# A change to a kernel

A Trainium2 kernel in raw Bass. Each change is traced through the code before it is run; then its result is given, and at the end why.

## The inputs

From the reference program:

~~~python
D_MODEL = 1024
BATCH = 1
SEQ = 256
DEPTH = 2
PLE_DIM = 256
SC_WIDTH = 512
SC_CONV = 3
GLA_HEADS = 4
GLA_DK = 64
GLA_DV = 128
GLA_GATE_RANK = 16
GLA_TAU = 16.0
GLA_CHUNK = 64
MLA_HEADS = 4
MLA_NOPE = 128
MLA_ROPE = 64
MLA_V = 128
MLA_Q_RANK = 256
MLA_KV_RANK = 128
ROPE_THETA = 10000.0
Q_BLOCK = 128
N_GROUPS = 8
EXPERTS_PER_GROUP = 8
N_EXPERTS = N_GROUPS * EXPERTS_PER_GROUP
TOP_K = 2
EXPERT_HIDDEN = 256
MOE_BLOCK = 128
DN_ALPHA = (2 * DEPTH) ** 0.25
DN_BETA = (8 * DEPTH) ** -0.25
LN_EPS = 1e-5
RMS_EPS = 1e-6
GLA_QK = GLA_HEADS * GLA_DK
GLA_VW = GLA_HEADS * GLA_DV
MLA_QK = MLA_NOPE + MLA_ROPE
MLA_VW = MLA_HEADS * MLA_V
IN_SPLIT_SIZES = (SC_WIDTH, SC_WIDTH, SC_WIDTH,
                  GLA_QK, GLA_QK, GLA_VW, GLA_GATE_RANK, GLA_VW,
                  MLA_Q_RANK, MLA_KV_RANK, MLA_ROPE,
                  D_MODEL, D_MODEL, D_MODEL)
BR_WIDTH = SC_WIDTH + GLA_VW + MLA_VW
kernel_name = "hybrid_conv_gla_mla_hmoe_deepnorm"
~~~

The reference program's inputs, by name, type and shape:

~~~text
x: float32 [1, 256, 1024]
p: float32 [2, 1, 256, 256]
positions: int32 [1, 256]
ln0_g: float32 [1024]
ln0_b: float32 [1024]
w_in: float32 [2, 1024, 6608]
w_conv: float32 [2, 3, 512]
w_gla_gate: float32 [2, 16, 256]
b_gla_gate: float32 [2, 256]
gla_norm_g: float32 [2, 128]
mla_q_norm_g: float32 [2, 256]
mla_kv_norm_g: float32 [2, 128]
w_uq: float32 [2, 256, 768]
w_ukv: float32 [2, 128, 1024]
w_br: float32 [2, 1536, 1024]
w_o: float32 [2, 1024, 1024]
ln1_g: float32 [2, 1024]
ln1_b: float32 [2, 1024]
w_grp: float32 [2, 1024, 8]
b_grp: float32 [2, 8]
w_exp: float32 [2, 1024, 8, 8]
b_exp: float32 [2, 8, 8]
w_gate: float32 [2, 64, 1024, 256]
w_up: float32 [2, 64, 1024, 256]
w_down: float32 [2, 64, 256, 1024]
ln2_g: float32 [2, 1024]
ln2_b: float32 [2, 1024]
w_ple_gate: float32 [2, 1024, 1024]
b_ple_gate: float32 [2, 1024]
w_ple_up: float32 [2, 256, 1024]
ln3_g: float32 [2, 1024]
ln3_b: float32 [2, 1024]
~~~

## The kernel

This version passes the check below. Parts that the changes do not touch are left out, as marked.

~~~python
from contextlib import ExitStack
import numpy as np
import concourse.bass as bass
from concourse import mybir
F32 = mybir.dt.float32
I32 = mybir.dt.int32
U32 = mybir.dt.uint32
ALU = mybir.AluOpType
ACT = mybir.ActivationFunctionType
AX = mybir.AxisListType
D, SEQ, DEPTH, PLE = 1024, 256, 2, 256
T, K = SEQ // 128, D // 128
# ... lines 13 to 15 left out
NG, EPG, NE, HID = 8, 8, 64, 256
# ... lines 17 to 19 left out
NLG = NG + NE
# ... lines 21 to 27 left out
C_GATE = C_LAT + LAT
RING = 12
SLOT = 2048
GROUPS = NE // 4
OVER = 16
ALLG = GROUPS + OVER // 4
ROUND = 2
# ... lines 35 to 38 left out
BROW = {"a": 0, "b": 1, "c": 2}
# ... lines 40 to 55 left out
UNITS += ["wo_0", "wo_1", "wo_2", "wo_3", "ln1"]
MOE0 = len(UNITS)
MOE_UNITS = ALLG * 12
# ... lines 59 to 61 left out
OVERG = OVER // 4
MID = GROUPS // 2
SIG, MERGED, EARLY, LATE, XSLOT = RING + 1, RING, RING + 2, RING + 8, RING + 9
SLOTS = RING + 10
def plan():
    order, last, landings, over_landings, layers = list(range(RING)), {}, {}, {}, []
    last[order[-1]], landings[order[-1]] = 0, 1
    for L in range(DEPTH):
# ... lines 70 to 74 left out
        for s in range(ALLG):
# ... lines 76 to 79 left out
            last[i] = None
        for q, slot in enumerate(slots):
            prev.append(last.get(slot))
            last[slot] = 1 + L * PER_LAYER + q
            table = over_landings if MOE0 + 12 * MID <= q < MOE0 + 12 * (MID + OVERG) else landings
            table[slot] = table.get(slot, 0) + 1
            land.append(landings.get(slot, 0))
            over.append(over_landings.get(slot, 0))
        carried = order[-1]
        order = [r[4], r[5], r[11], r[0], r[1], r[2], r[3], r[6], r[7], r[8], r[9], r[10]]
        layers.append(dict(slots=slots, prev=prev, land=land, over=over, carried=carried))
    return layers
# ... lines 92 to 98 stand in the diff
    ctx = ExitStack()
    with ctx:
        def sb(name, shape, dt=F32):
            return ctx.enter_context(nc.sbuf_tensor(name, shape, dt))
        def sem(name):
            return ctx.enter_context(nc.semaphore(name))
        ring = sb("ring", [128, RING, SLOT])
        x = sb("x", [128, T, D])
        xT = sb("xT", [128, K, SEQ])
        ident = sb("ident", [128, 128])
        gmask = sb("gmask", [128, 128], I32)
        smask = sb("smask", [128, 128])
        tri = sb("tri", [128, 128])
        ones = sb("ones", [128, 128])
        iota = sb("iota", [128, NE])
# ... lines 114 to 116 left out
        pads = sb("pads", [128, 2560])
# ... lines 118 to 135 left out
        S = sb("scratch", [128, NS])
# ... lines 137 to 203 left out
        NR = 4 * (ALLG + 1)
        rankx = v2(area(T * NR), T, NR)
        wx = v2(area(T * NR), T, NR)
        nov = v2(area(NE), NE)
        cum = v2(area(NE), NE)
        ov = v2(area(4 * OVER), 4, OVER)
        cnt = v2(area(NE), NE)
# ... lines 211 to 216 left out
        PwT = pads[:, 1792:2048]
        Psel = [pads[:, 2048 + 256 * i:2304 + 256 * i].rearrange("p (t n) -> p t n", t=T) for i in range(2)]
        lg = pads[:, 1024:1168].rearrange("p (t n) -> p t n", t=T)
        rt = pads[:, 1168:1296].rearrange("p (t n) -> p t n", t=T)
        asg = pads[:, 1296:1424].rearrange("p (t n) -> p t n", t=T)
        alpha_ident = pads[:, 1424:1552]
        big = [pads[:, 1024 * i:1024 * i + 1024].rearrange("p (a b) -> p a b", a=OVER) for i in range(2)]
        oe = sb("oe", [128, OVER + 1], I32)
# ... lines 225 to 230 left out
        full = [sem(f"job_full{p}") for p in range(4)]
        free = [sem(f"job_free{p}") for p in range(4)]
        landed = [sem(f"landed{i}") for i in range(SLOTS)]
        over_landed = [sem(f"over_landed{i}") for i in range(SLOTS)]
        ring_free = sem("ring_free")
        x_ready = sem("x_ready")
        small = sem("small_loads")
        pre = [sem("first_x0"), sem("first_x1")]
        pre_pos, pre_vec = sem("first_positions"), sem("first_vec")
        ln0_full, lnT_ready, xfinal = sem("ln0_full"), sem("lnT_ready"), sem("x_final")
        inv_ready, pads_zero = sem("inv_ready"), sem("pads_zero")
        consts, ident_ready = sem("consts"), sem("ident_ready")
        dve_chain, act_chain = sem("dve_chain"), sem("act_chain")
        pool_chain = sem("pool_chain")
        ev = {n: sem(n) for n in (
            "lat_squares lat_normed kr_ready zabs_ready lnz_ready "
            "bcum_ready exps_ready gla_in_ready ktF_ready qr_ready "
            "ya_ready max0_ready exp0_ready "
            "soft0_ready max1_ready exp1_ready soft1_ready o_squares "
            "xp_ready gmax_ready gexp_ready dtop_ready etop_ready asg_ready over_ready table_ready "
            "alpha_ready acc_begun cs_ready ang_ready").split()}
        sig_used, pgs_sig = sem("sig_used"), sem("ple_sigmoid")
        P_ready, gathered, xg_a, xg_d = sem("P_ready"), sem("gathered"), sem("xg_by_act"), sem("xg_by_dve")
        pwt_full, pwt_ready = sem("pwt_full"), sem("pwt_ready")
        h_full, silu_ready, h_ready = sem("h_full"), sem("silu_ready"), sem("h_ready")
        ht_full, ht_ready = sem("ht_full"), sem("ht_ready")
        y_full, y_ready = sem("y_full"), sem("y_ready")
        combined = sem("combined")
# ... lines 259 to 265 stand in the diff
            n = JOBS.index(name)
            return n % 4, len([j for j in JOBS[n % 4:n:4] if j != "none"])
        def pair(name):
            p = job(name)[0]
            return ps[:, 2 * p:2 * p + 2, :].rearrange("p a b -> p (a b)")
        def half(name, i):
            return ps[:, 2 * job(name)[0] + i, :]
        def wait_full(eng, name, L):
            p, i = job(name)
            eng.wait_ge(full[p], L * JOBS_OF[p] + (i + 1))
        def wait_free(eng, name, L):
            p, i = job(name)
            eng.wait_ge(free[p], L * JOBS_OF[p] + (i + 1))
# ... lines 279 to 290 left out
        def unit(name, L):
            return slot_ap(PLAN[L]["slots"][unit_pos(name)])
        def wait_unit(eng, name, L):
            q = unit_pos(name)
            eng.wait_ge(landed[PLAN[L]["slots"][q]], 16 * PLAN[L]["land"][q])
# ... lines 296 to 300 left out
        def once(eng, name, L):
            eng.wait_ge(ev[name], L + 1)
# ... lines 303 to 307 left out
            def link(self, ins):
                self.c += 1
                ins.then_inc(self.s, 1)
                self.eng.wait_ge(self.s, self.base + self.c)
        def xT_turn(L, rnd, t):
            return 6 * L + 2 * rnd + t + 1
        def power(L, what, t=0):
            return {"ln0": 1 + t, "lat": 3 + 8 * L, "o": 4 + 8 * L, "ln1": 5 + 8 * L + t, "ln2": 7 + 8 * L + t,
# ... lines 316 to 318 left out
        def _(sp):
# ... lines 320 to 322 left out
            def wait_slot(q, L):
# ... lines 324 to 326 left out
                elif slot == XSLOT:
                    once(sp, "xp_ready", L)
                    once(sp, "acc_begun", L)
# ... lines 330 to 336 left out
            def w_rows(w, L, r0, nk, c0, nc_):
                return w[L:L + 1, r0:r0 + 128 * nk, c0:c0 + nc_].rearrange("l (k p) n -> p (l k) n", p=128)
            def rows_unit(q, L, w, r0, nk, c0, nc_):
                dst = slot_ap(PLAN[L]["slots"][q])[:, 0:nk * nc_].rearrange("p (k n) -> p k n", k=nk)
                issue(q, L, w_rows(w, L, r0, nk, c0, nc_), dst)
            def small_loads(L):
# ... lines 343 to 354 left out
                sp.dma_start(br[:, NG:NLG], a["b_exp"][L:L + 1, :].to_broadcast([128, NE])).then_inc(small, 16)
# ... lines 356 to 360 left out
            for L in range(DEPTH):
                for q, name in enumerate(UNITS):
# ... lines 363 to 372 left out
                    elif name.startswith("gate_"):
                        c0 = C_GATE + D * BROW[name[5]] + 512 * int(name[6])
                        rows_unit(q, L, a["w_in"], 512 * int(name[7]), 4, c0, 512)
# ... lines 376 to 379 left out
                    elif name == "ln1":
                        issue(q, L, a["ln1"][L:L + 1, :, :].rearrange("l g d -> l (g d)")
                              .to_broadcast([128, 2 * D]), slot_ap(PLAN[L]["slots"][q]))
                def load(q, n, experts, arrived, step=None):
# ... lines 384 to 389 left out
                    src = w[bass.ds(experts[n % 4], 1), :, :]
# ... lines 391 to 393 left out
                def load_group(q, experts, arrived, step=None, part=range(12)):
                    for n in part:
                        load(q, n, experts, arrived, step)
                def experts_of(s, g=None):
                    if g is None:
                        return [L * NE + 4 * s + j for j in range(4)]
                    return [g * 8 + (L * NE + 4 * s + j) for j in range(4)]
                GATE_UP, DOWN_LO, DOWN_HI = range(8), range(8, 10), range(10, 12)
                def load_section(m, s, pairs):
# ... lines 403 to 405 left out
                    with sp.Fori(0, pairs) as g:
                        for uu in range(2):
                            two, one = 2 + uu, 1 + uu
# ... lines 409 to 414 left out
                once(sp, "over_ready", L)
                alone(sp)
                n_over = sp.value_load(oe[0:1, OVER:OVER + 1], min_val=0, max_val=OVER)
                with sp.If(n_over > 0):
                    once(sp, "table_ready", L)
                    alone(sp)
                    with sp.Fori(0, OVERG // 2) as g:
                        for uu in range(2):
                            es = [sp.value_load(oe[0:1, bass.ds(g * 8 + (4 * uu + j), 1)], min_val=0, max_val=NE - 1)
                                  for j in range(4)]
                            load_group(MOE0 + 12 * (MID + uu), [e + L * NE for e in es], over_landed, g * 24)
                with sp.Else():
                    sp.sem_inc(ring_free, 12 * OVERG)
                    for q in range(MOE0 + 12 * MID, MOE0 + 12 * (MID + OVERG)):
                        sp.sem_inc(over_landed[PLAN[L]["slots"][q]], 16)
                load_section(*SECTIONS[1], PAIRS - 1)
                for m in range(GROUPS - 2, GROUPS):
                    load_group(MOE0 + 12 * (m + OVERG), experts_of(m), landed)
# ... lines 433 to 446 left out
            for t in range(T):
                sp.wait_ge(xfinal, xT_turn(DEPTH, 0, t))
# ... lines 449 to 451 left out
        def _(pool):
            for sm in (*free, x_ready):
                pool.sem_inc(sm, 1)
# ... lines 455 to 473 left out
            pool.affine_select(out=gmask_f[:, :], in_=gmask_f[:, :], compare_op=ALU.is_ge, fill=0.0, base=0,
                               pattern=[[1, 128]], channel_multiplier=-1)
            pool.affine_select(out=smask[:, :], in_=smask[:, :], compare_op=ALU.is_ge, fill=-1e30, base=0,
                               pattern=[[-1, 128]], channel_multiplier=1)
            pool.affine_select(out=tri[:, :], in_=tri[:, :], compare_op=ALU.is_gt, fill=0.0, base=0,
                               pattern=[[1, 128]], channel_multiplier=-1)
            pool.iota(iota[:, :], [[1, NE]], base=0, channel_multiplier=0, allow_small_or_imprecise_dtypes=True)
            c(pool.iota(iota32m[:, :], [[32, 7]], base=32, channel_multiplier=0, allow_small_or_imprecise_dtypes=True))
            c(pool.memset(gmask_f[0:64, 64:128], 0.0))
            c(pool.tensor_copy(gmask[:, :], gmask_f[:, :]))
            pool.memset(st[:, 63:64], 0.0).then_inc(consts, 1)
            def rsqrt(out, ms, eps, n):
# ... lines 486 to 491 stand in the diff
            for t in range(T):
                rsqrt_of_norm(0, "ln0", t, t + 1)
            for L in range(DEPTH):
                once(pool, "lat_squares", L)
                rsqrt(st[:, 4:8], st[:, 0:4], RMS_EPS, power(L, "lat"))
                once(pool, "o_squares", L)
                rsqrt(st[:, 40:48], st[:, 40:48], RMS_EPS, power(L, "o"))
# ... lines 499 to 504 stand in the diff
                        pool.memset(pads[:, :], 0.0).then_inc(pads_zero, 1)
        @block.tensor
        def _(pe):
            mm = pe.matmul
            def start_job(name, L):
                wait_free(pe, name, L)
            def end_job(name, ins):
                ins.then_inc(full[job(name)[0]], 1)
            def fm(name, units, L, nk=K, rhs=None, m_of=None):
                for un in units:
                    wait_unit(pe, un, L)
                start_job(name, L)
                per = nk // len(units)
                w = [unit(un, L).rearrange("p (k n) -> p k n", k=per) for un in units]
# ... lines 519 to 527 left out
            def tm_tile(name, units, L, ncols, t):
# ... lines 529 to 532 left out
                w = [unit(un, L)[:, 0:4 * ncols].rearrange("p (k n) -> p k n", k=4) for un in units]
# ... lines 534 to 554 left out
            def transposes_of_x(prefix, rnd, L, t):
                for n, part in enumerate(("lo", "hi")):
                    name = f"{prefix}{t}_{part}"
# ... lines 558 to 567 left out
            def wait_xT(prefix, L, t):
                for part in ("lo", "hi"):
                    wait_read(pe, f"{prefix}{t}_{part}", L)
            def tm_quarter(name, unit_names, lhsT, L, t, n, between=None):
                start_job(name, L)
                for k in range(K):
                    if (t, n) == (0, 0) and k % 2 == 0:
                        wait_unit(pe, unit_names[k // 2], L)
                    w = unit(unit_names[k // 2], L).rearrange("p (k n) -> p k n", k=2)
# ... lines 577 to 588 left out
            for L in range(DEPTH):
# ... lines 590 to 596 left out
                pe.wait_ge(xfinal, xT_turn(L, 0, 1))
# ... lines 598 to 616 left out
                once(pe, "lat_normed", L)
# ... lines 618 to 623 left out
                once(pe, "kr_ready", L)
# ... lines 625 to 634 left out
                wuq = unit("uq", L)[:, 0:2 * MH * (NOPE + ROPE)].rearrange("p (k h n) -> p k h n", k=2, h=MH)
# ... lines 636 to 651 left out
                wukv = unit("ukv", L)[:, 0:MH * (NOPE + MV)].rearrange("p (h n) -> p h n", h=MH)
# ... lines 653 to 662 left out
                once(pe, "ktF_ready", L)
# ... lines 664 to 672 left out
                once(pe, "qr_ready", L)
# ... lines 674 to 682 left out
                once(pe, "gla_in_ready", L)
# ... lines 684 to 717 left out
                once(pe, "soft0_ready", L)
                once(pe, "soft1_ready", L)
# ... lines 720 to 768 left out
                for b in BRANCHES:
                    for h in range(2):
                        fm(f"gate_{b}{h}", (f"gate_{b}{h}0", f"gate_{b}{h}1"), L, rhs=xT)
                        if h == 0 and b == "a":
                            once(pe, "ya_ready", L)
# ... lines 774 to 778 left out
                        w = unit(un, L).rearrange("p (k n) -> p k n", k=4)
# ... lines 780 to 805 left out
                def begin_acc(t):
                    start_job(f"acc{t}", L)
                    pe.wait_ge(xfinal, xT_turn(L, 1, t))
# ... lines 809 to 814 left out
                once(pe, "alpha_ready", L)
# ... lines 816 to 823 left out
                once(pe, "asg_ready", L)
                r = half("rank", 0)
                pe_release(1)
                flush(mm(r[:, 0:NE], tri[:, :], asg[:, 0, :], start=True, stop=True))
                mm(r[:, NE:2 * NE], tri[:, :], asg[:, 1, :], start=True, stop=False)
                mm(r[:, NE:2 * NE], ones[:, :], asg[:, 0, :], start=False, stop=True)
                mm(r[:, 2 * NE:3 * NE], ones[:, :], asg[:, 0, :], start=True, stop=False)
                ins = mm(r[:, 2 * NE:3 * NE], ones[:, :], asg[:, 1, :], start=False, stop=True)
# ... lines 832 to 835 left out
                once(pe, "xp_ready", L)
# ... lines 837 to 842 left out
                def gather(c, pb):
                    pe.wait_ge(P_ready, c)
                    for k in range(K):
                        for t in range(T):
                            ins = mm(ps[:, k // 4, (k % 4) * 128:(k % 4) * 128 + 128], xT[:, k, 128 * t:128 * t + 128],
                                     Psel[pb][:, t, :], start=(t == 0), stop=(t == T - 1))
                    ins.then_inc(gathered, 1)
                def gather_taken(c):
                    pe.wait_ge(xg_a, c)
                    pe.wait_ge(xg_d, c)
# ... lines 853 to 863 left out
                                if i == 1 and k == K - 1 and j == 2:
                                    ins.then_inc(ring_free, 3)
                        if i == 0:
                            ins.then_inc(ring_free, 4)
                            keep_clock(ps[:, 3, 0:256].rearrange("p (a n) -> p a n", a=2), idle)
                    ins.then_inc(h_full, 1)
                def hidden_transposes(c):
                    pe.wait_ge(h_ready, c)
                    for cc in range(2):
                        ins = pe.transpose(ps[:, 3, 128 * cc:128 * cc + 128], hperm[:, cc, :], ident[:, :])
                        if cc == 0:
                            ins.then_inc(ring_free, 1)
# ... lines 876 to 881 stand in the diff
                def down(s, arrived, count, step=0):
                    w = [slot_of(s, 8 + j, arrived, count, step).rearrange("p (c n) -> p c n", c=2) for j in range(4)]
                    for n in range(2):
                        for cc in range(2):
                            for j in range(4):
                                ins = mm(ps[32 * j:32 * j + 32, n, :], hT[:, cc, 32 * j:32 * j + 32],
                                         w[j][:, cc, n * 512:n * 512 + 512], start=(cc == 0), stop=(cc == 1))
                                if n == 1 and cc == 1 and j == 2:
                                    ins.then_inc(ring_free, 3)
                    ins.then_inc(y_full, 1)
                def combine(c, alone_behind=False, ends=False):
                    pe.wait_ge(y_ready, c)
                    pe.wait_ge(pwt_ready, c)
                    for t in range(T):
                        for n in range(2):
                            ins = mm(half(f"acc{t}", n), PwT[:, 128 * t:128 * t + 128],
# ... lines 898 to 906 left out
                def p_transposes():
                    start_job("pTr", L)
                    wait_unit(pe, "p", L)
                    pin = unit("p", L)[:, 0:T * PLE].rearrange("p (t n) -> p t n", t=T)
# ... lines 911 to 915 left out
                def section(s0, ends):
                    c0 = L * ALLG + s0
                    def turn(uu, c, step, idle=0):
                        gather(c + 2, (uu + 1) % 2)
                        hidden_transposes(c + 1)
                        gather_taken(c + 2)
                        weight_transposes(c + 1, uu % 2)
                        down(s0 + uu, landed, "land", step)
                        if idle:
                            pe.wait_ge(pwt_ready, c + 1)
                        gate_up(s0 + uu + 1, landed, "land", step, idle=idle)
                        combine(c + 1)
                    gather(c0 + 1, 0)
                    gather_taken(c0 + 1)
                    gate_up(s0, landed, "land", first=True)
                    with pe.Fori(0, PAIRS) as g:
                        for uu in range(2):
                            turn(uu, g * 2 + (c0 + uu), g)
                    turn(MID - 2, c0 + MID - 2, 0, IDLE["last up"] if ends else 0)
                    hidden_transposes(c0 + MID)
                    weight_transposes(c0 + MID, 1)
                    down(s0 + MID - 1, landed, "land")
                    if ends:
                        pe.wait_ge(pwt_ready, c0 + MID)
                        p_transposes()
                    combine(c0 + MID, True, ends)
                section(0, False)
                once(pe, "over_ready", L)
                alone(pe)
                n_over = pe.value_load(oe[0:1, OVER:OVER + 1], min_val=0, max_val=OVER)
                with pe.If(n_over > 0):
                    with pe.Fori(0, OVERG // 2) as g:
                        for uu in range(2):
                            c = g * 2 + (L * ALLG + MID + uu + 1)
                            gather(c, 0)
                            gather_taken(c)
                            gate_up(MID + uu, over_landed, "over", g, first=True)
                            hidden_transposes(c)
                            weight_transposes(c, 0)
                            down(MID + uu, over_landed, "over", g)
                            combine(c, True)
                with pe.Else():
                    pe.drain()
                    for sm in (gathered, pwt_full, h_full, ht_full, y_full, combined):
                        pe.sem_inc(sm, OVERG)
                section(MID + OVERG, True)
                def ple_up(n, t):
                    if t == 0:
                        start_job(f"pu{n}", L)
                    w = unit("pup", L).rearrange("p (k n) -> p k n", k=2)
# ... lines 966 to 990 left out
        def _(act):
# ... lines 992 to 1018 left out
            for L in range(DEPTH):
# ... lines 1020 to 1035 left out
                once(act, "lat_squares", L)
                copy_out("glr", L, glrT, pair("glr")[0:LR, 0:SEQ])
                once(act, "zabs_ready", L)
# ... lines 1039 to 1047 left out
                once(act, "bcum_ready", L)
# ... lines 1049 to 1060 left out
                for t, sct in ((0, sc0), (1, sc1)):
                    once(act, f"max{t}_ready", L)
# ... lines 1063 to 1079 left out
                once(act, "ya_ready", L)
# ... lines 1081 to 1094 left out
                def permuted(t):
                    wait_full(act, f"logit{t}", L)
                    act.wait_ge(xfinal, xT_turn(L, 1, t))
# ... lines 1098 to 1101 left out
                once(act, "gmax_ready", L)
                for t in range(T):
                    ins = act.activation(rt[:, t, 40:48], lg[:, t, 0:NG], ACT.Exp, bias=rt[:, t, 16:17],
                                         accum_out=rt[:, t, 17:18])
                ins.then_inc(ev["gexp_ready"], 1)
                once(act, "dtop_ready", L)
                act.activation(rt[:, :, 19:20], rt[:, :, 18:19], ACT.Exp).then_inc(ev["etop_ready"], 1)
# ... lines 1109 to 1120 left out
                def section(s0):
                    c0 = L * ALLG + s0
                    take_gather(c0 + 1)
                    with act.Fori(0, MID - 1) as g:
                        take_silu(g + (c0 + 1))
                        take_gather(g + (c0 + 2))
                        take_hidden(g + (c0 + 1))
                        take_down(g + (c0 + 1))
                    take_silu(c0 + MID)
                    take_hidden(c0 + MID)
                    take_down(c0 + MID)
                section(0)
                once(act, "over_ready", L)
                alone(act)
                n_over = act.value_load(oe[0:1, OVER:OVER + 1], min_val=0, max_val=OVER)
                with act.If(n_over > 0):
                    with act.Fori(0, OVERG) as g:
                        c = g + (L * ALLG + MID + 1)
# ... lines 1139 to 1142 left out
                with act.Else():
                    act.drain()
                    for sm in (xg_a, silu_ready, ht_ready, y_ready):
                        act.sem_inc(sm, OVERG)
                section(MID + OVERG)
# ... lines 1148 to 1159 left out
        def _(dve):
            ch = Chain(dve, dve_chain)
# ... lines 1162 to 1164 left out
            def signal(name, ins):
                ins.then_inc(ev[name], 1)
# ... lines 1167 to 1174 left out
            def gain_and_bias(v, L, rnd, t):
                dve.wait_ge(x_ready, xT_turn(L, rnd, t) + 1)
                link(dve.tensor_tensor(x[:, t, :], x[:, t, :], v[:, 0, :], ALU.mult))
                dve.tensor_tensor(x[:, t, :], x[:, t, :], v[:, 1, :], ALU.add).then_inc(xfinal, 1)
                dve.wait_ge(xfinal, xT_turn(L, rnd, t))
            def rows(slot):
                return slot_ap(slot).rearrange("p (g d) -> p g d", g=2)
            def rows_of(name, L):
                return unit(name, L).rearrange("p (g d) -> p g d", g=2)
            def rows_ln3(L):
                return rows_of("ln3", L - 1) if L else rows(PLAN[0]["carried"])
            def xT_high(prefix, L, t, gb):
                name = f"{prefix}{t}_hi"
                wait_full(dve, name, L)
                for k in range(4, K):
                    ins = dve.tensor_scalar(xT[:, k, 128 * t:128 * t + 128],
                                            half(name, 0)[:, (k - 4) * 128:(k - 3) * 128],
                                            gb[:, k:k + 1], gb[:, K + k:K + k + 1], ALU.mult, ALU.add)
# ... lines 1193 to 1210 left out
            link(dve.tensor_scalar(cos[:, :, :], sin[:, :, :], float(1 / (2 * np.pi)), 12582912.0, ALU.mult, ALU.add))
# ... lines 1212 to 1215 left out
            for c in (c1, c2, c3):
                link(dve.scalar_tensor_tensor(sin[:, :, :], cos[:, :, :], -c, sin[:, :, :], ALU.mult, ALU.add))
# ... lines 1218 to 1221 left out
            ins = dve.tensor_scalar(cos[:, :, :], cos[:, :, :], -1.0, float(np.pi / 2), ALU.mult, ALU.add)
            signal("ang_ready", ins)
            for L in range(DEPTH):
                xT_high("xT", L, 1, lnT)
                wait_ln3(dve, L)
                for t in range(T):
                    gain_and_bias(rows_ln3(L), L, 0, t)
# ... lines 1229 to 1244 left out
                for i in range(2):
                    dve.tensor_tensor(krp[:, :, i, 64 * i:64 * i + 32], m[0], m[1], ALU.subtract)
                    ins = dve.tensor_tensor(krp[:, :, i, 64 * i + 32:64 * i + 64], m[2], m[3], ALU.add)
                signal("kr_ready", ins)
# ... lines 1249 to 1253 left out
                signal("lat_normed", ins)
# ... lines 1255 to 1258 left out
                for i in range(2):
                    ins = dve.tensor_scalar(zb[:, i, :], pair("z")[:, i * SEQ:i * SEQ + SEQ], vecT[:, 12 + i:13 + i],
                                            None, ALU.add)
# ... lines 1262 to 1265 left out
                signal("zabs_ready", ins)
                once(dve, "lnz_ready", L)
                link(dve.scalar_tensor_tensor(zb, zb, 0.0, za, ALU.min, ALU.subtract))
                for i in range(2):
                    for c in range(4):
                        o = slice(64 * c, 64 * c + 64)
                        ins = dve.tensor_tensor_scan(bcum[:, i, o], ones[:, 0:64], zb[:, i, o], 0.0, ALU.mult, ALU.add)
# ... lines 1273 to 1275 left out
                signal("bcum_ready", ins)
                once(dve, "exps_ready", L)
                wait_read(dve, "gqk", L)
                ins = dve.tensor_tensor(ktF, qk[:, 2:4, :], E3, ALU.mult)
                signal("ktF_ready", ins)
                dve.tensor_tensor(ke, qk[:, 2:4, :], E2, ALU.mult)
                for h in range(GH):
                    o = slice(64 * (h % 2), 64 * (h % 2) + 64)
                    ins = dve.tensor_tensor(qpad[o, h, :], qk[o, h // 2, :], E1[o, h // 2, :], ALU.mult)
                signal("gla_in_ready", ins)
# ... lines 1286 to 1298 left out
                ins = dve.tensor_tensor(qr[:, :, :, 32:64], rope_tmp[2], rope_tmp[3], ALU.add)
                signal("qr_ready", ins)
# ... lines 1301 to 1312 left out
                def mask_and_max(t, name, sct, n):
# ... lines 1314 to 1317 left out
                    ins = dve.tensor_tensor(sct[:, :, n - 128:n], src[:, :, n - 128:n],
                                            smask[:, :].unsqueeze(1).to_broadcast([128, MH, 128]), ALU.add)
                    done(name, ins)
                    wait_read(dve, name, L)
                    link(dve.tensor_reduce(st[:, 16 + 4 * t:20 + 4 * t], sct, AX.X, ALU.max))
                    ins = dve.tensor_scalar(st[:, 24 + 4 * t:28 + 4 * t], st[:, 16 + 4 * t:20 + 4 * t], -SCALE, None, ALU.mult)
                    signal(f"max{t}_ready", ins)
                def normalise(t, sct, n):
                    once(dve, f"exp{t}_ready", L)
                    link(dve.reciprocal(st[:, 48 + 4 * t:52 + 4 * t], st[:, 32 + 4 * t:36 + 4 * t]))
                    for h in range(MH):
                        ins = dve.tensor_scalar(sct[:, h, :], sct[:, h, :], st[:, 48 + 4 * t + h:49 + 4 * t + h], None, ALU.mult)
                    signal(f"soft{t}_ready", ins)
# ... lines 1331 to 1335 left out
                for c in (1, 2):
                    if c == 2:
                        wait_full(dve, "kv2", L)
                    for i in range(2):
                        ins = dve.scalar_tensor_tensor(St[:, c, i, :], St[:, c - 1, i, :],
                                                       E1[:, i, 64 * c + 63:64 * c + 64],
                                                       kvp[c][:, i * 256:i * 256 + 256], ALU.mult, ALU.add)
# ... lines 1343 to 1358 left out
                for tap in (1, 0):
                    for i in range(4):
                        ins = dve.scalar_tensor_tensor(ac[:, i, :], u[:, i, tap:SEQ + tap],
                                                       vecT[:, 4 * tap + i:4 * tap + i + 1], ac[:, i, :],
                                                       ALU.mult, ALU.add)
                    link(ins)
                wait_read(dve, "ab", L)
                signal("ya_ready", dve.tensor_tensor(yaT, yaT, ac, ALU.mult))
# ... lines 1367 to 1378 left out
                for b in BRANCHES:
                    for h in range(2):
# ... lines 1381 to 1387 left out
                        else:
# ... lines 1389 to 1391 left out
                            dve.tensor_tensor(dst, dst, sig[n % 2], ALU.add).then_inc(sig_used, 1)
                            dve.wait_ge(sig_used, 4 * L + (n - 1))
                        n += 1
                def residual(t, n):
                    name, o = f"wo{t}{n}", slice(512 * n, 512 * n + 512)
                    wait_full(dve, name, L)
                    ins = dve.scalar_tensor_tensor(x[:, t, o], x[:, t, o], ALPHA, half(name, 0), ALU.mult, ALU.add)
                    done(name, ins)
                    wait_read(dve, name, L)
                    ln_stats(x, t, n)
                residual(0, 0)
                residual(0, 1)
                moments(0)
                normalise_x(x, L, "ln1", 0)
                residual(1, 0)
                xT_high("x1T", L, 0, vecT[:, 17:33])
                wait_unit(dve, "ln1", L)
                gain_and_bias(rows_of("ln1", L), L, 1, 0)
                residual(1, 1)
# ... lines 1411 to 1417 stand in the diff
                for t in range(T):
                    wait_read(dve, f"logit{t}", L)
                alone(dve)
                for t in range(T):
                    ins = dve.max(rt[:, t, 0:8], lg[:, t, 0:NG])
                link(ins)
                for t in range(T):
                    dve.tensor_scalar(rt[:, t, 16:17], rt[:, t, 0:1], -1.0, None, ALU.mult)
                    ins = dve.max_index(idx[:, t, :], rt[:, t, 0:8], lg[:, t, 0:NG])
                signal("gmax_ready", ins)
                once(dve, "gmax_ready", L)
                link(dve.tensor_copy(rt[:, :, 20:21], idx[:, 0:2, 0:1]))
                for t in range(T):
                    ins = dve.tensor_scalar(rt[:, t, 32:40], iota[:, 0:NG], rt[:, t, 20:21], None, ALU.is_equal)
                link(ins)
                for t in range(T):
                    o = big[0].rearrange("p a b -> p (a b)")[:, 64 * t:64 * t + 64].rearrange("p (e g) -> p e g", e=EPG)
                    ins = dve.tensor_tensor(o, lg[:, t, NG:NLG].rearrange("p (g e) -> p e g", e=EPG),
                                            rt[:, t, 32:40].unsqueeze(1).to_broadcast([128, EPG, NG]), ALU.mult)
                link(ins)
                link(dve.tensor_reduce(rt[:, :, 48:56], big[0].rearrange("p a b -> p (a b)")[:, 0:128]
                                       .rearrange("p (t e g) -> p t e g", t=2, e=EPG), AX.X, ALU.add))
                alone(dve)
                for t in range(T):
                    ins = dve.max(rt[:, t, 8:16], rt[:, t, 48:56])
                link(ins)
                alone(dve)
                for t in range(T):
                    ins = dve.max_index(idx[:, 2 + t, :], rt[:, t, 8:16], rt[:, t, 48:56])
                signal("dtop_ready", dve.tensor_tensor(rt[:, :, 18:19], rt[:, :, 9:10], rt[:, :, 8:9], ALU.subtract))
                once(dve, "dtop_ready", L)
                link(dve.tensor_copy(rt[:, :, 21:23], idx[:, 2:4, 0:2]))
                for i in range(2):
                    ins = dve.scalar_tensor_tensor(rt[:, :, 25 + i:26 + i], rt[:, :, 20:21], float(EPG),
                                                   rt[:, :, 21 + i:22 + i], ALU.mult, ALU.add)
                link(ins)
                for t in range(T):
                    ins = dve.tensor_scalar(asg[:, t, :], iota[:, :], rt[:, t, 25:26], None, ALU.is_equal)
                link(ins)
                for t in range(T):
# ... lines 1458 to 1474 stand in the diff
                                         asg, ALU.add, ALU.mult)
                ins = dve.tensor_copy(cnt, rk[:, 2 * NE:3 * NE])
                done("rank", ins)
                wait_read(dve, "rank", L)
# ... lines 1479 to 1503 stand in the diff
                        return ap.unsqueeze(1).to_broadcast([128, OVER, NE])
                    link(dve.tensor_tensor_scan(cum, ones[:, 0:NE], nov, 0.0, ALU.mult, ALU.add))
                    link(dve.tensor_tensor(big[0], over_e(cum), i16, ALU.is_le))
                    dve.tensor_reduce(ov[:, 0, :], big[0], AX.X, ALU.add)
                    link(dve.tensor_tensor(big[1], big[0], over_e(nov), ALU.mult))
                    link(dve.tensor_reduce(ov[:, 1, :], big[1], AX.X, ALU.add))
                    link(dve.tensor_tensor(ov[:, 2, :], iota[:, 0:OVER], ov[:, 1, :], ALU.subtract))
                    link(dve.tensor_scalar(ov[:, 2, :], ov[:, 2, :], 1.0, 32.0, ALU.add, ALU.mult))
                    signal("table_ready", dve.tensor_scalar(oe[:, 0:OVER], ov[:, 0, :], float(NE - 1), None, ALU.min))
                    link(dve.tensor_tensor(big[0], over_e(iota[:, :]),
                                           ov[:, 0, :].unsqueeze(2).to_broadcast([128, OVER, NE]), ALU.is_equal))
                    for t in range(T):
                        link(dve.tensor_tensor(big[1], big[0], over_e(rankx[:, t, 0:NE]), ALU.mult))
                        link(dve.tensor_reduce(rankx[:, t, NE:NE + OVER], big[1], AX.X, ALU.add))
                        dve.tensor_tensor(rankx[:, t, NE:NE + OVER], rankx[:, t, NE:NE + OVER], ov[:, 2, :],
                                          ALU.subtract)
                        link(dve.tensor_tensor(big[1], big[0], over_e(wx[:, t, 0:NE]), ALU.mult))
                        link(dve.tensor_reduce(wx[:, t, NE:NE + OVER], big[1], AX.X, ALU.add))
                def take_gather(c):
                    dve.wait_ge(gathered, c)
                    dve.tensor_copy(xgT[:, 4:8, :].rearrange("p k n -> p (k n)"), ps[:, 1, :]).then_inc(xg_d, 1)
                def take_hidden(c):
                    dve.wait_ge(silu_ready, c)
                    dve.tensor_tensor(hperm.rearrange("p c q -> p q c"), silu.rearrange("p (q c) -> p q c", c=2),
                                      ps[:, 2, 256:512].rearrange("p (q c) -> p q c", c=2), ALU.mult).then_inc(h_ready, 1)
# ... lines 1529 to 1537 stand in the diff
                        ch.base, ch.c = g * ROUND_LINKS + begun, 0
                        for uu in range(ROUND):
                            c = g * ROUND + (c0 + uu + 1)
# ... lines 1541 to 1547 stand in the diff
                    take_gather(c0 + MID)
                    take_PwT(c0 + MID - 1)
                    take_hidden(c0 + MID)
                    take_PwT(c0 + MID)
                section(0, 0)
                start = ch.base + ch.c
                n_over = dve.value_load(oe[0:1, OVER:OVER + 1], min_val=0, max_val=OVER)
                with dve.If(n_over > 0):
                    ch.base, ch.c = start, 0
                    dve.wait_ge(combined, L * (ALLG - 1) + MID)
                    table()
                    alone(dve)
                    assert ch.c == TABLE_LINKS
# ... lines 1561 to 1580 stand in the diff
                    for h in range(2):
                        link(dve.bn_stats(st6[:, t, h, :], half(f"acc{t}", h)))
                    moments(t)
                for t in range(T):
                    dve.wait_ge(power_out, power(L, "ln2", t))
                    ins = dve.tensor_scalar(x[:, t, :], pair(f"acc{t}"), mv[:, t, 0:1], rstd[:, t:t + 1],
                                            ALU.subtract, ALU.mult)
                    ins.then_inc(x_ready, 1)
                    dve.wait_ge(x_ready, xT_turn(L, 2, t) + 1)
                    dve.sem_inc(free[job(f"acc{t}")[0]], 1)
                for t in range(T):
                    xT_high("x2T", L, t, vecT[:, 33:49])
                wait_unit(dve, "ln2", L)
                for t in range(T):
                    gain_and_bias(rows_of("ln2", L), L, 2, t)
                wait_unit(dve, "bple", L)
                wait_read(dve, "pu1", L)
                def ple(t, n):
                    o, name = slice(512 * n, 512 * n + 512), f"pg{t}{n}"
                    wait_full(dve, name, L)
                    done(name, dve.tensor_tensor(pgs[:, n, t, :], half(name, 0), unit("bple", L)[:, o], ALU.add))
                    dve.wait_ge(pgs_sig, 4 * L + 2 * t + n + 1)
                    link(dve.tensor_tensor(pgs[:, n, t, :], pgs[:, n, t, :], pus[:, n, t, :], ALU.mult))
                    link(dve.scalar_tensor_tensor(x[:, t, o], x[:, t, o], ALPHA, pgs[:, n, t, :], ALU.mult, ALU.add))
# ... lines 1605 to 1612 left out
                if last:
                    wait_ln3(dve, DEPTH)
                    gain_and_bias(rows_ln3(DEPTH), DEPTH, 0, 0)
# ... lines 1616 to 1620 left out
                if last:
                    gain_and_bias(rows_ln3(DEPTH), DEPTH, 0, 1)
def kernel(**inputs):
# ... lines 1624 to 1626 left out
    lay = {
# ... lines 1628 to 1630 left out
        "w_exp": arr["w_exp"].reshape(DEPTH, D, NE), "b_exp": arr["b_exp"].reshape(DEPTH, NE),
        "w_gate": arr["w_gate"].reshape(DEPTH * NE, D, HID), "w_up": arr["w_up"].reshape(DEPTH * NE, D, HID),
        "w_down": arr["w_down"].reshape(DEPTH * NE, HID, D),
# ... lines 1634 to 1646 left out
~~~

## The check

Each version is built for the chip and then run in the instruction-level simulator with its race detector on. The run must end, and the outputs must be finite and agree with the reference within bounds. A version can fail by a data race, a semaphore race, a deadlock, NaN or inf, wrong values, a read of memory that it has not written, or a refusal by the build. The simulator fills memory that was never written with NaN and refuses most reads of bytes that still belong to an earlier tile. The race detector takes semaphore waits and drains, with what follows from them, as order. Queue order serves between TensorE's matmuls and transposes, except in the row-tile case below; on another engine it does not order a compute instruction's write after an earlier compute instruction's read, whatever the distance. It also counts as data races, when nothing orders them, two engines on one PSUM bank and 32-partition quadrant, reads included; two matmuls from different row tiles of one tiling mode into one bank and quadrant; and two Pool instructions in which different Q7 cores both read or both write the same 16 partitions, the cores being counted from each operand's start partition. A wait on an engine's compute instruction covers its earlier compute instructions. Most reads of SBUF or PSUM bytes last written under another tensor's name are refused, padding included.

## Change 1, to the kernel above

~~~diff
--- before.py
+++ after.py
@@ -92,7 +92,7 @@
 PLAN = plan()
 SMALL_LOADS = 14
 IDLE = {"first LayerNorm": 6, "second tile": 1, "router": 2, "first P": 1, "last up": 8, "second LayerNorm": 6}
-ROUND_LINKS, OVER_LINKS, TABLE_LINKS = ROUND, 1, 15
+ROUND_LINKS, OVER_LINKS, TABLE_LINKS = 0, 0, 15
 SECTIONS = ((0, 0), (MID, MID + OVERG))
 PAIRS = (MID - 2) // 2
 def build(nc, a):
@@ -259,7 +259,8 @@
         out_done = sem("out_done")
         passed = sem("waits_passed")
         power_in, power_out = sem("power_in"), sem("power_out")
-        eps_added = sem("eps_added")
+        eps_added, gained = sem("eps_added"), sem("gained")
+        weights_ready = sem("weights_ready")
         def bank(p, i=0):
             return 2 * (p % 4) + i
         def job(name):
@@ -486,6 +487,14 @@
                 pool.tensor_scalar(out, ms, eps, None, ALU.add).then_inc(eps_added, 1)
                 pool.wait_ge(eps_added, n)
                 pool.tensor_tensor(out, out, minus_half[:, 0:out.shape[1]], ALU.pow).then_inc(power_out, 1)
+            def gain_and_bias_of_second_tile(L):
+                v = unit("ln1", L).rearrange("p (g d) -> p g d", g=2)
+                wait_unit(pool, "ln1", L)
+                for part in ("lo", "hi"):
+                    wait_full(pool, f"x1T1_{part}", L)
+                pool.tensor_tensor(x[:, 1, :], x[:, 1, :], v[:, 0, :], ALU.mult).then_inc(gained, 1)
+                pool.wait_ge(gained, L + 1)
+                pool.tensor_tensor(x[:, 1, :], x[:, 1, :], v[:, 1, :], ALU.add).then_inc(xfinal, 1)
             def rsqrt_of_norm(L, what, t, n):
                 pool.wait_ge(power_in, n)
                 rsqrt(rstd[:, t:t + 1], mv[:, t, 1:2], LN_EPS, power(L, what, t))
@@ -499,6 +508,8 @@
                 for i in range(3):
                     for t in range(T):
                         rsqrt_of_norm(L, f"ln{i + 1}", t, 6 * L + 2 * i + t + 3)
+                    if i == 0:
+                        gain_and_bias_of_second_tile(L)
                     if i == 1 and L + 1 < DEPTH:
                         for t in range(T):
                             wait_full(pool, f"acc{t}", L)
@@ -876,6 +887,7 @@
                     ins.then_inc(ht_full, 1)
                 def weight_transposes(c, pb):
                     pe.wait_ge(ht_ready, c)
+                    pe.wait_ge(weights_ready, c)
                     for t in range(T):
                         ins = pe.transpose(ps[:, 3, 256 + 128 * t:384 + 128 * t], Pw[pb][:, t, :], ident[:, :])
                     ins.then_inc(pwt_full, 1)
@@ -1411,7 +1423,6 @@
                 moments(1)
                 normalise_x(x, L, "ln1", 1)
                 xT_high("x1T", L, 1, vecT[:, 17:33])
-                gain_and_bias(rows_of("ln1", L), L, 1, 1)
                 for t in range(T):
                     wait_full(dve, f"logit{t}", L)
                     done(f"logit{t}", dve.tensor_tensor(lg[:, t, :], half(f"logit{t}", 0)[:, 0:NLG], br[:, :], ALU.add))
@@ -1458,17 +1469,6 @@
                     ins = dve.scalar_tensor_tensor(asg[:, t, :], iota[:, :], rt[:, t, 26:27], asg[:, t, :],
                                                    ALU.is_equal, ALU.add)
                 signal("asg_ready", ins)
-                once(dve, "etop_ready", L)
-                once(dve, "gexp_ready", L)
-                link(dve.scalar_tensor_tensor(rt[:, :, 23:24], rt[:, :, 19:20], 1.0, rt[:, :, 17:18], ALU.add, ALU.mult))
-                link(dve.reciprocal(rt[:, :, 23:24], rt[:, :, 23:24]))
-                link(dve.tensor_tensor(rt[:, :, 24:25], rt[:, :, 23:24], rt[:, :, 19:20], ALU.mult))
-                for t in range(T):
-                    dve.tensor_scalar(wx[:, t, 0:NE], iota[:, :], rt[:, t, 25:26], rt[:, t, 23:24], ALU.is_equal, ALU.mult)
-                    ins = dve.tensor_scalar(big[0][:, t, :], iota[:, :], rt[:, t, 26:27], rt[:, t, 24:25],
-                                            ALU.is_equal, ALU.mult)
-                link(ins)
-                link(dve.tensor_tensor(wx[:, :, 0:NE], wx[:, :, 0:NE], big[0][:, 0:2, :], ALU.add))
                 wait_full(dve, "rank", L)
                 rk = half("rank", 0)
                 dve.scalar_tensor_tensor(rankx[:, :, 0:NE], rk[:, 0:2 * NE].rearrange("p (t e) -> p t e", t=2), 1.0,
@@ -1479,25 +1479,33 @@
                 dve.memset(rankx[:, :, NE + OVER:NR], -1.0)
                 dve.memset(wx[:, :, NE + OVER:NR], 0.0)
                 link(dve.tensor_scalar(rankx[:, :, 0:NE], rankx[:, :, 0:NE], 1.0, None, ALU.subtract))
-                def build_P(col, pb):
+                def build_P(col, pb, n):
                     iota_b = iota[:, 0:32].unsqueeze(1).to_broadcast([128, 4, 32])
                     for t in range(T):
                         o = Psel[pb][:, t, :].rearrange("p (j r) -> p j r", j=4)
                         ins = dve.tensor_tensor(o, rankx[:, t, col].unsqueeze(2).to_broadcast([128, 4, 32]), iota_b,
                                                 ALU.is_equal)
-                    link(ins)
+                    ins.then_inc(P_ready, 1)
+                    dve.wait_ge(P_ready, n)
+                def weigh_P(col, pb):
                     for t in range(T):
                         ins = dve.tensor_tensor(Pw[pb][:, t, :].rearrange("p (j r) -> p j r", j=4),
                                                 Psel[pb][:, t, :].rearrange("p (j r) -> p j r", j=4),
                                                 wx[:, t, col].unsqueeze(2).to_broadcast([128, 4, 32]), ALU.mult)
-                    ins.then_inc(P_ready, 1)
-                build_P(slice(0, 4), 0)
-                build_P(slice(4, 8), 1)
-                link(dve.tensor_scalar(nov, cnt, 32.0, None, ALU.is_gt))
-                for m in range(2, 8):
-                    link(dve.scalar_tensor_tensor(nov, cnt, 32.0 * m, nov, ALU.is_gt, ALU.add))
-                link(dve.tensor_reduce(cum[:, 0:1], nov, AX.X, ALU.add))
-                signal("over_ready", dve.tensor_copy(oe[:, OVER:OVER + 1], cum[:, 0:1]))
+                    ins.then_inc(weights_ready, 1)
+                build_P(slice(0, 4), 0, L * ALLG + 1)
+                once(dve, "etop_ready", L)
+                once(dve, "gexp_ready", L)
+                link(dve.scalar_tensor_tensor(rt[:, :, 23:24], rt[:, :, 19:20], 1.0, rt[:, :, 17:18], ALU.add, ALU.mult))
+                link(dve.reciprocal(rt[:, :, 23:24], rt[:, :, 23:24]))
+                link(dve.tensor_tensor(rt[:, :, 24:25], rt[:, :, 23:24], rt[:, :, 19:20], ALU.mult))
+                for t in range(T):
+                    dve.tensor_scalar(wx[:, t, 0:NE], iota[:, :], rt[:, t, 25:26], rt[:, t, 23:24], ALU.is_equal, ALU.mult)
+                    ins = dve.tensor_scalar(PwT[:, 64 * t:64 * t + 64], iota[:, :], rt[:, t, 26:27], rt[:, t, 24:25],
+                                            ALU.is_equal, ALU.mult)
+                link(ins)
+                link(dve.tensor_tensor(wx[:, :, 0:NE], wx[:, :, 0:NE], PwT[:, 0:128].rearrange("p (t e) -> p t e", t=2), ALU.add))
+                weigh_P(slice(0, 4), 0)
                 def table():
                     i16 = iota[:, 0:OVER].unsqueeze(2).to_broadcast([128, OVER, NE])
                     def over_e(ap):
@@ -1529,9 +1537,19 @@
                 def take_PwT(c):
                     dve.wait_ge(pwt_full, c)
                     dve.tensor_copy(PwT, ps[:, 3, 256:512]).then_inc(pwt_ready, 1)
+                def count_overfull():
+                    link(dve.tensor_scalar(nov, cnt, 32.0, None, ALU.is_gt))
+                    for m in range(2, 8):
+                        link(dve.scalar_tensor_tensor(nov, cnt, 32.0 * m, nov, ALU.is_gt, ALU.add))
+                    link(dve.tensor_reduce(cum[:, 0:1], nov, AX.X, ALU.add))
+                    signal("over_ready", dve.tensor_copy(oe[:, OVER:OVER + 1], cum[:, 0:1]))
                 def section(s0, m0):
                     c0 = L * ALLG + s0
                     take_gather(c0 + 1)
+                    build_P(slice(4 * m0 + 4, 4 * m0 + 8), 1, c0 + 2)
+                    weigh_P(slice(4 * m0 + 4, 4 * m0 + 8), 1)
+                    if m0 == 0:
+                        count_overfull()
                     begun = ch.base + ch.c
                     alone(dve)
                     with dve.Fori(0, PAIRS) as g:
@@ -1541,7 +1559,8 @@
                             take_hidden(c)
                             take_gather(c + 1)
                             take_PwT(c)
-                            build_P(bass.ds(g * (4 * ROUND) + 4 * (m0 + uu + 2), 4), uu)
+                            build_P(bass.ds(g * (4 * ROUND) + 4 * (m0 + uu + 2), 4), uu, c + 2)
+                            weigh_P(bass.ds(g * (4 * ROUND) + 4 * (m0 + uu + 2), 4), uu)
                         assert ch.c == ROUND_LINKS
                     ch.base, ch.c = begun + PAIRS * ROUND_LINKS, 0
                     take_hidden(c0 + MID - 1)
@@ -1561,20 +1580,21 @@
                     with dve.Fori(0, OVERG) as g:
                         ch.base, ch.c = g * OVER_LINKS + (start + TABLE_LINKS), 0
                         c = g + (L * ALLG + MID + 1)
-                        build_P(bass.ds(g * 4 + NE, 4), 0)
+                        build_P(bass.ds(g * 4 + NE, 4), 0, c)
+                        weigh_P(bass.ds(g * 4 + NE, 4), 0)
                         take_gather(c)
                         take_hidden(c)
                         take_PwT(c)
                         assert ch.c == OVER_LINKS
                 with dve.Else():
                     dve.drain()
-                    for sm, n in ((P_ready, 1), (xg_d, 1), (pwt_ready, 1), (h_ready, 1), (dve_chain, OVER_LINKS)):
+                    for sm, n in ((P_ready, 1), (weights_ready, 1), (xg_d, 1), (pwt_ready, 1), (h_ready, 1)):
                         dve.sem_inc(sm, n * OVERG)
                     dve.sem_inc(dve_chain, TABLE_LINKS)
                     dve.sem_inc(ev["table_ready"], 1)
                 ch.base, ch.c = start + TABLE_LINKS + OVERG * OVER_LINKS, 0
-                build_P(slice(4 * MID, 4 * MID + 4), 0)
-                build_P(slice(4 * MID + 4, 4 * MID + 8), 1)
+                build_P(slice(4 * MID, 4 * MID + 4), 0, L * ALLG + MID + OVERG + 1)
+                weigh_P(slice(4 * MID, 4 * MID + 4), 0)
                 section(MID + OVERG, MID)
                 for t in range(T):
                     wait_full(dve, f"acc{t}", L)
~~~

### Trace

1. The hunks in order.
- Constants: `ROUND_LINKS` and `OVER_LINKS` become 0; `TABLE_LINKS` stays 15.
- New semaphores `gained` and `weights_ready`.
- Pool: `gain_and_bias_of_second_tile` touches x[:, 1, :], the ln1 slot, `gained` and `xfinal`. It is called at i == 0.
- TensorE: `weight_transposes` gains a wait on `weights_ready`.
- VectorE: the second ln1 `gain_and_bias` is removed; the weight block moves after the first P and its temporary moves from big[0] to PwT.
- `build_P` is split into `build_P` (Psel, `P_ready`) and `weigh_P` (Pw, `weights_ready`); overflow counting moves into `section`.
- The loop, the overflow branch, its Else and the second section's start follow the split.

2. Pool operands. v is a ring slot seen as [128, 2, 1024]; x[:, 1, :] is [128, 1024]. All are fp32 in SBUF. The Trainium skill's GPSIMD page bars PSUM operands, and none is used: `wait_full(pool, ...)` only reads a semaphore. Every operand starts at partition 0, so core k keeps its own 16 partitions. The add reads the product after `pool.wait_ge(gained, L + 1)`; one increment per layer gives 1, then 2.

3. Can Pool overwrite x while the transposes read it? Both x1T1_lo and x1T1_hi are waited on, and `end_job` increments `full` on a TensorE instruction. Those transposes read tile 1 after VectorE normalised it, so the residual and statistics reads stand behind them as well. The overwrite follows every earlier reader that is shown.

4. Can the `xfinal` counts be met by the wrong increment? For L = 0, tile 0 gives turn 3 and tile 1 gives turn 4. VectorE waits for 3 inside `gain_and_bias(rows_of("ln1", L), L, 1, 0)`, then does `residual(1, 1)` and `normalise_x(x, L, "ln1", 1)`; the transposes that Pool awaits need that result. So 3 precedes Pool's 4. Turn 5 comes from VectorE after acc1 is full, and `begin_acc(1)` waits for 4 first. For L = 1 the values are 9, 10, 11 with the same edges.

5. Removed waits: VectorE no longer waits for x_ready or xfinal at tile 1. Its next write of x is the ln2 normalisation, behind full acc1 and hence behind `begin_acc(1)`. The load into XSLOT waits for `xp_ready` and `acc_begun`, both of which follow consumers of final x.

6. Release of the ln1 slot: previously `asg_ready` implied that VectorE had finished with ln1; now Pool may still be reading it. `pe_release(1)` stands after `once(pe, "asg_ready", L)`. Is xfinal awaited before that? `begin_acc(t)` contains the wait for tile 1, but its calls are left out. They need alpha_ident, and eight lines stand between `alpha_ready` and `asg_ready`. Which unit that release covers is also left out. No printed line shows a fault, but this remains a risk.

7. Pool's order: ln1 rsqrt for both tiles, the new function, then ln2 rsqrt. VectorE gets both ln1 powers before x1T1 is needed, and the next power request is ln2. TensorE produces x1T1 without Pool's new result, so there is no cycle.

8. P_ready counts, ALLG = 20, MID = 8, L = 0. The first build waits for 1; the section start waits for 2. The loop has PAIRS = 3: g = 0 gives 3, 4; g = 1 gives 5, 6; g = 2 gives 7, 8. Overflow gives 9 to 12 through `n=c`, or the Else adds 4. Then 13, 14, and 15 to 20. L = 1 starts at 21. `weights_ready` runs through the same counts, with its Else entry, and weight_transposes(c) asks for the same c.

9. Psel reuse. At g = 0, uu = 0, c = 1: group 3 goes into Psel[0]. Gather 1 has finished, because `take_gather(c + 1)` waited for gathered 2. VectorE's own weigh_P read of group 1 is not ordered by queue. It is ordered thus: weigh_P increments `weights_ready`, TensorE waits for it in weight_transposes(1), `pwt_full` follows, and take_PwT(1) waits for that. Pw[0]'s transposes are covered by the same wait. The middle trip g = 1, uu = 1 (c = 4, group 6, Psel[1]) repeats this, as does the last, c = 6, group 8. At section ends take_PwT(7) and take_PwT(8) free both buffers for overflow and the second section. Each overflow trip ends with its own take_PwT(c).

10. Does weigh_P read finished Psel? `dve.wait_ge(P_ready, n)` stands between them. Its first wx read follows the linked add; in overflow it follows `table()`, whose writes of wx are linked.

11. New temporary: PwT is pads 1792 to 2048, of which 128 columns are used. The shape [128, 2, 64] matches wx[:, :, 0:64]. Both halves are written before `link(ins)`, and the add is linked before weigh_P and before take_PwT writes PwT again. The last layer's combines read PwT, but VectorE has since waited for full acc. The name is still pads, and the range misses rt, asg and Psel.

12. Moving the etop and gexp waits: before them VectorE now writes rankx, cnt, the last columns of wx and Psel[0], while ScalarE reads lg and reads and writes rt. The visible regions are disjoint, and the rt columns are read after both waits. Gather 1 may now start before etop; it writes banks 0 and 1 after VectorE's `wait_read(dve, "rank", L)` and TensorE's `once(pe, "xp_ready", L)`. The placement of rankx is left out.

13. Circularity in the section: TensorE does gather 1 with P_ready 1; VectorE and ScalarE take it; gate_up runs. VectorE builds and weighs group 2, counts overflow, then does take_hidden(1). TensorE's gather 2 needs only P_ready 2, hidden_transposes(1) needs h_ready 1, gather_taken(2) needs VectorE's next step, then weights_ready 1 is already set. `over_ready` is awaited by others only after their first section, so it arrives in time.

14. oe is written by the counted copy, then `alone(dve)` and the loop precede value_load. Chain counts: the split functions use no link, so ch.c is 0 in both loops. `begun` is taken after count_overfull. The table makes 7 + 2 × 4 = 15 links; its Else still adds 15.

15. PSUM bank 3: combine waits for pwt_ready before the next hidden_transposes, and weight_transposes still waits for ht_ready, so the new wait only delays it.

16. Weighing: no printed line yields a fault. The riskiest new access is Pool's overwrite of x[:, 1, :], closed by the waits on both x1T1 parts before and by `begin_acc`'s xfinal wait after. The doubt is the ln1 slot's release in step 6; were it open, a data race would follow. The forecast is a pass.

Verdict before the run: it passes the check (chance of passing: 80 in 100).

### Result

The version passed the check. It also gave the right result on a Trainium2 chip.

## Why change 1 passed

A near version failed with a data race:

~~~text
RaceCondition: Single-core race (core 0)
WRITE(pads) without proper synchronization with prior op READ(pads) which is DVE instruction #202, but this WRITE is only synchronized with DVE instructions through #192.
Prior Instruction I-7716 : DVE TensorTensor wait:S[dve_chain]>=49 out=[dt.float32@scratch_set+680:[[19592, 128], [84, 2], [1, 64]]] in=[dt.float32@scratch_set+680:[[19592, 128], [84, 2], [1, 64]], dt.float32@pads_set:[[2560, 128], [1, 128]]] op=AluOpType.add  update:S[dve_chain]++1
Current Instruction I-7012 : ACT TensorCopy wait:S[gathered]>=1 out=[dt.float32@pads_set:[[2560, 128], [1, 512]]] in=[dt.float32@ps_set:[[4096, 128], [1, 512]]]  update:S[xg_by_act]++1
~~~

From that version to this one (the hunks that bear on the fault; 3 others are left out):

~~~diff
--- before.py
+++ after.py
@@ -1503,15 +1502,9 @@
                 for t in range(T):
                     dve.tensor_scalar(wx[:, t, 0:NE], iota[:, :], rt[:, t, 25:26], rt[:, t, 23:24], ALU.is_equal, ALU.mult)
-                    ins = dve.tensor_scalar(big[0][:, t, :], iota[:, :], rt[:, t, 26:27], rt[:, t, 24:25],
+                    ins = dve.tensor_scalar(PwT[:, 64 * t:64 * t + 64], iota[:, :], rt[:, t, 26:27], rt[:, t, 24:25],
                                             ALU.is_equal, ALU.mult)
                 link(ins)
-                link(dve.tensor_tensor(wx[:, :, 0:NE], wx[:, :, 0:NE], big[0][:, 0:2, :], ALU.add))
-                for pb in range(2):
-                    weigh_P(slice(4 * pb, 4 * pb + 4), pb)
-                link(dve.tensor_scalar(nov, cnt, 32.0, None, ALU.is_gt))
-                for m in range(2, 8):
-                    link(dve.scalar_tensor_tensor(nov, cnt, 32.0 * m, nov, ALU.is_gt, ALU.add))
-                link(dve.tensor_reduce(cum[:, 0:1], nov, AX.X, ALU.add))
-                signal("over_ready", dve.tensor_copy(oe[:, OVER:OVER + 1], cum[:, 0:1]))
+                link(dve.tensor_tensor(wx[:, :, 0:NE], wx[:, :, 0:NE], PwT[:, 0:128].rearrange("p (t e) -> p t e", t=2), ALU.add))
+                weigh_P(slice(0, 4), 0)
                 def table():
                     i16 = iota[:, 0:OVER].unsqueeze(2).to_broadcast([128, OVER, NE])
~~~

The place most easily broken is the weight temporary. The first `build_P` increments `P_ready` before the weights are computed, so `gather` 1 may run and ScalarE may copy it into pads columns 0 to 511 while VectorE is still weighing.

The near version put the temporary in `big[0][:, 0:2, :]`, pads columns 0 to 127. Its message names the pair: I-7716, DVE #202, the add into wx that reads 128 pads columns, and I-7012, the ACT copy after `S[gathered]>=1` writing 512. Counting back from #202 over one add, four `tensor_scalar`, three linked operations and the second `build_P` (two instructions; its place there is in a left-out hunk, and is inferred from the loop that weighs both buffers) gives #192, the instruction that raises `P_ready` to 1. That is all the copy waits for.

The passing version holds the temporary in the first 128 columns of `PwT`, pads columns 1792 to 1919. The next write there is VectorE's `take_PwT(1)`, behind `pwt_full`, `weights_ready` and so the add; the old layer's `combine` reads are behind the full acc waits. In the kernel before the change `big[0]` was safe, since the weights came before the first `P_ready`.

The rule comes from the code and the message; the Trainium skill agrees that engines are ordered only by semaphores.

The trace in hindsight. The forecast was right. Step 11 comes closest to deciding it: it checks the `PwT` columns, their writers and their earlier readers. The trace did not reach why the temporary left `big[0]`: step 12 sees that "Gather 1 may now start before etop" but follows it only into PSUM banks 0 and 1, not to ScalarE's copy into pads, and step 16 ranks Pool's write of x as the riskiest. Steps 3, 4 and 8 to 10 close other moves, and the counts in steps 4, 8, 9 and 14 recompute. Steps 5, 6 and 12 rest partly on left-out lines: what sets `xp_ready` and `acc_begun`, which unit `pe_release(1)` frees, and where rankx lies. The pass settles those doubts for the checker.

To carry over. When a signal that releases another engine is moved ahead of work that used to precede it, list the scratch bytes that work still uses and check them against every write the released chain makes, under aliased views of the same tensor too.
